# A change to a kernel

A Trainium2 kernel in raw Bass. Each change is traced through the code before it is run; then its result is given, and at the end why.

## The inputs

From the reference program:

~~~python
D_MODEL = 1024
BATCH = 1
SEQ = 256
DEPTH = 2
HEAD_DIM = 64
D_MIX = D_MODEL
RET_HEADS = D_MIX // 4 // HEAD_DIM
RET_W = RET_HEADS * HEAD_DIM
SWA_HEADS = D_MIX // 2 // HEAD_DIM
SWA_KV_HEADS = 2
SWA_GROUP = SWA_HEADS // SWA_KV_HEADS
SWA_W = SWA_HEADS * HEAD_DIM
SWA_KV_W = SWA_KV_HEADS * HEAD_DIM
CONV_CH = D_MIX - RET_W - SWA_W
CONV_GROUPS = 4
CONV_GROUP_DIM = CONV_CH // CONV_GROUPS
CONV_WIDTH = 31
WINDOW = 128
BLOCK = 128
RET_CHUNK = 128
ROPE_THETA = 500000.0
ROPE_DIM = HEAD_DIM // 4
RET_ROPE_THETA = 10000.0
D_FF = 256 * ((8 * D_MODEL // 3 + 255) // 256)
N_EXPERTS = 8
TOP_K = 2
D_FF_EXPERT = 7 * D_MODEL // 2
EPS = 1e-6
NEG_INF = -1e30
N_DENSE = (DEPTH + 1) // 2
N_MOE = DEPTH // 2
D_IN = 4 * RET_W + SWA_W + 2 * SWA_KV_W + 2 * CONV_CH
SPLITS = [RET_W, 2 * RET_W, 3 * RET_W, 4 * RET_W, 4 * RET_W + SWA_W,
          4 * RET_W + SWA_W + SWA_KV_W, 4 * RET_W + SWA_W + 2 * SWA_KV_W]
_drawn_inputs = setup_inputs
def setup_inputs(seed: int = 0) -> dict:
    key = jax.random.key(seed)
    ks = jax.random.split(key, 24)
    f32 = jnp.float32
    def nrm(k, shape, scale):
        return jax.random.normal(k, shape, f32) * scale
    return {
        "x": nrm(ks[0], (BATCH, SEQ, D_MODEL), 1.0),
        "norm_mix_g": 1.0 + nrm(ks[1], (DEPTH, D_MODEL), 0.02),
        "w_in": nrm(ks[2], (DEPTH, D_MODEL, D_IN), D_MODEL ** -0.5),
        "ret_gn_g": 1.0 + nrm(ks[3], (DEPTH, RET_W), 0.02),
        "attn_sinks": nrm(ks[4], (DEPTH, SWA_HEADS), 0.5),
        "conv_dw_w": nrm(ks[5], (DEPTH, CONV_WIDTH, CONV_CH), CONV_WIDTH ** -0.5),
        "conv_dw_b": nrm(ks[6], (DEPTH, CONV_CH), 0.02),
        "conv_ln_g": 1.0 + nrm(ks[7], (DEPTH, CONV_CH), 0.02),
        "conv_ln_b": nrm(ks[8], (DEPTH, CONV_CH), 0.02),
        "conv_pw_w": nrm(ks[9], (DEPTH, CONV_GROUPS, CONV_GROUP_DIM, CONV_GROUP_DIM), CONV_GROUP_DIM ** -0.5),
        "w_out": nrm(ks[10], (DEPTH, D_MIX, D_MODEL), D_MIX ** -0.5),
        "norm_ffn_g": 1.0 + nrm(ks[11], (DEPTH, D_MODEL), 0.02),
        "ffn_w_gate": nrm(ks[12], (N_DENSE, D_MODEL, D_FF), D_MODEL ** -0.5),
        "ffn_w_up": nrm(ks[13], (N_DENSE, D_MODEL, D_FF), D_MODEL ** -0.5),
        "ffn_w_down": nrm(ks[14], (N_DENSE, D_FF, D_MODEL), D_FF ** -0.5),
        "moe_router": nrm(ks[15], (N_MOE, D_MODEL, N_EXPERTS), D_MODEL ** -0.5),
        "moe_w_gate": nrm(ks[16], (N_MOE, N_EXPERTS, D_MODEL, D_FF_EXPERT), D_MODEL ** -0.5),
        "moe_w_up": nrm(ks[17], (N_MOE, N_EXPERTS, D_MODEL, D_FF_EXPERT), D_MODEL ** -0.5),
        "moe_w_down": nrm(ks[18], (N_MOE, N_EXPERTS, D_FF_EXPERT, D_MODEL), D_FF_EXPERT ** -0.5),
        "final_norm_g": 1.0 + nrm(ks[19], (D_MODEL,), 0.02),
    }
def setup_inputs(seed=0):
    import zlib
    import numpy as np
    out = dict(_drawn_inputs(seed))
    spreads = {}
    factors = {'ret_gn_g': 13.156,
     'attn_sinks': 8.801,
     'conv_ln_b': 3.444,
     'final_norm_g': 22.808,
     'conv_dw_b': 2.795,
     'conv_ln_g': 4.72,
     'norm_ffn_g': 3.585}
    for name, (base, spread) in spreads.items():
        noise = np.random.default_rng([zlib.crc32(name.encode()), seed]).standard_normal(out[name].shape)
        drawn = base * np.exp(spread * noise) if base else spread * noise
        out[name] = __import__('jax').numpy.asarray(drawn.astype(out[name].dtype))
    for name, factor in factors.items():
        out[name] = (out[name] * factor).astype(out[name].dtype)
    return out
~~~

## The kernel

This version passes the check below. Parts that the changes do not touch are left out, as marked.

~~~python
from contextlib import ExitStack
import numpy as np
import concourse.bass as bass
from concourse import mybir
F32 = mybir.dt.float32
F32R = mybir.dt.float32r
BF16 = mybir.dt.bfloat16
I32 = mybir.dt.int32
ALU = mybir.AluOpType
ACT = mybir.ActivationFunctionType
AX = mybir.AxisListType.X
P = 128
SEQ, DM = 256, 1024
DEPTH = 2
NT = SEQ // P
KD = DM // P
HD = 64
RH, RW = 4, 256
SH, SG = 8, 4
CC, CW = 256, 31
NC_CH = CC // P
FF = 2816
FE = 3584
NE = 8
EPS = 1e-6
# ... lines 26 to 30 left out
WIN_UNITS, WOUT_UNITS = 9, 4
MIX_UNITS = WIN_UNITS + WOUT_UNITS
FC = FF // 256
EC = FE // 512
FFN_BASE = MIX_UNITS
MIX_BASE = [0, MIX_UNITS + 3 * FC]
MOE_BASE = MIX_BASE[1] + MIX_UNITS
# ... lines 38 to 43 stand in the diff
               ("ret_cos", NT * 32), ("ret_sin", NT * 32), ("swa_cos", NT * 8), ("swa_sin", NT * 8),
               ("decay", RH * 384), ("band", 2 * P), ("rev8", NE), ("idx8", NE)):
    CONST[_n] = (_at, _w)
    _at += _w
NCONST = _at
def shape_constants():
    c = np.zeros((P, NCONST), np.float32)
    def put(name, value):
        a, w = CONST[name]
        c[:, a:a + w] = np.asarray(value, np.float32).reshape(-1, w)
# ... lines 54 to 58 left out
    put("slot0", np.tile(p, (P, 1)))
    put("slot1", np.tile(p + P, (P, 1)))
    for name, theta, half in (("ret", 10000.0, 32), ("swa", 500000.0, 8)):
        inv = (1.0 / (np.float32(theta) ** (np.arange(half, dtype=np.float32) / np.float32(half)))).astype(np.float32)
        ang = np.arange(SEQ, dtype=np.float32)[:, None] * inv[None, :]
        for f, g in (("cos", np.cos), ("sin", np.sin)):
            put(f"{name}_{f}", g(ang).astype(np.float32).reshape(NT, P, half).transpose(1, 0, 2))
# ... lines 66 to 72 stand in the diff
    put("idx8", np.tile(np.arange(NE), (P, 1)))
    return c
def trunk(nc, t_in, out):
    ctx = ExitStack()
    with ctx:
        def sb(name, shape, dt=F32):
            return ctx.enter_context(nc.sbuf_tensor(name, shape, dt))
# ... lines 80 to 91 left out
        t_hi = sb("t_hi", [P, KD, SEQ], F32R)
        t_lo = sb("t_lo", [P, KD, SEQ], F32R)
# ... lines 94 to 97 left out
        work = sb("work", [P, NT * 1792])
# ... lines 99 to 103 left out
        conv = sb("conv", [P, NC_CH, SEQ])
        conv_sq = sb("conv_sq", [P, NC_CH, SEQ])
        conv_rstd = sb("conv_rstd", [P, SEQ])
        pw = sb("pw", [P, NC_CH, P])
        scores = [h[:, :, :].rearrange("p t n -> p (t n)")[:, 0:1536], sb("scores1", [P, 1536])[:, :]]
        ident_bf = sb("ident_bf", [P, P], BF16)
        band_bf = sb("band_bf", [P, 2 * P], BF16)
        probs_t = sb("probs_t", [P, SG, 384])
        sq_t = sb("sq_t", [P, SG, SEQ])
# ... lines 113 to 119 stand in the diff
        small = sb("small", [P, 256])
        table = sb("table", [P, 4], I32)
        h_t = work[:, 0:KD * SEQ].rearrange("p (k n) -> p k n", k=KD)
# ... lines 123 to 132 stand in the diff
            return const[:, a:a + w]
        ident, before, ones, mean = (const_ap(n) for n in ("ident", "before", "ones", "mean"))
        raw_loaded = [sem(f"raw_loaded{i}") for i in range(RAW)]
        hi_done, lo_done, multiplied = sem("hi_done"), sem("lo_done"), sem("multiplied")
        vec_step, act_step, pool_step = sem("vec_step"), sem("act_step"), sem("pool_step")
        const_loaded, router_loaded = sem("const_loaded"), sem("router_loaded")
# ... lines 139 to 142 left out
        x_updated = sem("x_updated")
        sq_summed, ms_done, rms_done = sem("sq_summed"), sem("ms_done"), sem("rms_done")
        h_normed = sem("h_normed")
        h_turned, t_hi_done, t_lo_done = sem("h_turned"), sem("t_hi_done"), sem("t_lo_done")
        stored = sem("stored")
        names = """chan_loaded chan_turned chan_done sinks_loaded pw_loaded pw_zeroed pads_zeroed
            gate_done glu_done z_copied conv_done conv_mean conv_centred conv_squared conv_var conv_var_eps
# ... lines 150 to 156 stand in the diff
        logits_made, top_two, second_exp, chosen, ranked, routed, table_made = (
            sem(n) for n in "logits_made top_two second_exp chosen ranked routed table_made".split())
        picks_made, x_gathered, x_hi, x_lo, g_turned, g_copied, y_copied, scattered, x_final = (
            sem(n) for n in "picks_made x_gathered x_hi x_lo g_turned g_copied y_copied scattered x_final".split())
# ... lines 161 to 163 left out
        def load_unit(sp, c, turn, source, split_dims=None):
            if not (isinstance(turn, int) and c + 6 * turn < RAW):
                sp.wait_ge(lo_done, u_count(c - RAW, turn))
            dst = raw[:, c % RAW, :].rearrange("p (k n) -> p k n", k=source.shape[1])
            sp.dma_start(dst, source).then_inc(raw_loaded[c % RAW], 16)
        def split_hi(act, c, turn):
            act.wait_ge(raw_loaded[c % RAW], 16 * (turn + (c // RAW + 1)))
            if not (isinstance(turn, int) and c + 6 * turn < SPLIT):
                act.wait_ge(multiplied, u_count(c - SPLIT, turn))
            act.activation(w_hi[:, c % SPLIT, :], raw[:, c % RAW, :], ACT.Copy).then_inc(hi_done, 1)
        def split_lo(dve, c, turn):
            dve.wait_ge(hi_done, u_count(c, turn))
            dve.tensor_tensor(w_lo[:, c % SPLIT, :], raw[:, c % RAW, :], w_hi[:, c % SPLIT, :].bitcast(F32),
                              ALU.subtract).then_inc(lo_done, 1)
        def unit(c, k):
            return [w[:, c % SPLIT, :].rearrange("p (k n) -> p k n", k=k) for w in (w_hi, w_lo)]
# ... lines 180 to 186 stand in the diff
        def tokens2(b):
            return b[:, :].rearrange("p (t n) -> p t n", t=2)
        HI_LO = ((0, 0), (0, 1), (1, 0))
        win_v = [t_in["w_in"][l].rearrange("(k p) n -> p k n", p=P) for l in range(DEPTH)]
        wout_v = [t_in["w_out"][l].rearrange("(k p) n -> p k n", p=P) for l in range(DEPTH)]
        fg_v, fu_v = (t_in[n][0].rearrange("(k p) n -> p k n", p=P) for n in ("ffn_w_gate", "ffn_w_up"))
        fd_v = t_in["ffn_w_down"][0].rearrange("(k p) n -> p k n", p=P)
        eg_v, eu_v, ed_v = (t_in[n][0].rearrange("e (k p) n -> p e k n", p=P)
                            for n in ("moe_w_gate", "moe_w_up", "moe_w_down"))
# ... lines 196 to 202 stand in the diff
        def _(sp):
            def load_layer_vectors(l):
                s = S[l]
                if l:
                    sp.wait_ge(S[0]["chan_turned"], 1)
                    sp.wait_ge(S[0]["y_lo_done"], 8)
                sp.dma_start(chan_rows[0:CW, :], t_in["conv_dw_w"][l]).then_inc(s["chan_loaded"], 16)
                for r, n in enumerate(("conv_dw_b", "conv_ln_g", "conv_ln_b", "ret_gn_g")):
                    sp.dma_start(chan_rows[CW + r:CW + r + 1, :], t_in[n][l:l + 1, :]).then_inc(s["chan_loaded"], 16)
                sp.dma_start(sinks[:, :], t_in["attn_sinks"][l:l + 1, :].broadcast_to([P, SH])).then_inc(s["sinks_loaded"], 16)
                sp.wait_ge(s["pw_zeroed"], 1)
                for g in range(4):
                    a = 64 * (g % 2)
                    sp.dma_start(pw[a:a + 64, g // 2, a:a + 64], t_in["conv_pw_w"][l, g]).then_inc(s["pw_loaded"], 16)
            def load_mixer(l, first, last):
# ... lines 218 to 227 stand in the diff
                sp.dma_start(gain_rows[n * KD:(n + 1) * KD, :], g.rearrange("(k p) -> k p", p=P)).then_inc(gain_loaded, 16)
            sp.dma_start(const[:, :], t_in["constants"]).then_inc(const_loaded, 16)
            load_mixer(0, 0, 2)
# ... lines 231 to 235 left out
            with sp.Fori(0, (FC - 1) // 2) as it:
                for j in range(2):
                    a = c + 2 + 3 * j
                    cols = bass.ds(it * 512 + (256 + 256 * j), 256)
                    load_unit(sp, a, it, fg_v[:, :, cols])
                    load_unit(sp, a + 1, it, fd_v[:, bass.ds(it * 4 + 2 * j, 2), :])
                    load_unit(sp, a + 2, it, fu_v[:, :, cols])
            load_unit(sp, c + 3 * FC - 1, 0, fd_v[:, 2 * (FC - 1):2 * FC, :])
            load_layer_vectors(1)
            load_mixer(1, 0, MIX_UNITS)
            sp.wait_ge(S[1]["y_lo_done"], 8)
            sp.dma_start(router, t_in["moe_router"][0].rearrange("(k p) e -> p k e", p=P)).then_inc(router_loaded, 16)
            def load_item(e, turn):
                c = MOE_BASE
                def pair(c, turn, view, chunk, rows):
                    for k in range(2):
                        if rows:
                            source = view[:, e, bass.ds(chunk * 4 + 2 * k, 2), :]
# ... lines 254 to 267 left out
            sp.wait_ge(logits_made, 1)
            sp.dma_start(gain_last, t_in["final_norm_g"].unsqueeze(0).broadcast_to([P, DM])).then_inc(last_gain_loaded, 16)
            sp.wait_ge(table_made, 1)
# ... lines 271 to 275 left out
            for t in range(NT):
                sp.wait_ge(h_normed, 8 + t + 1)
                sp.dma_start(out_v[:, t, :], h[:, t, :]).then_inc(stored, 16)
            sp.wait_ge(stored, 16 * NT)
        @block.gpsimd
        def _(pool):
# ... lines 282 to 286 left out
            def rope(heads, first, half, tab, done):
                view = z[:, :, first:first + heads * HD].rearrange("p t (h d) -> p t h d", d=HD)
                cos, sin = (const_ap(f"{tab}_{f}").rearrange("p (t d) -> p t d", t=NT) for f in ("cos", "sin"))
                a, b = (r[:, 0:heads * half].rearrange("p (h d) -> p h d", d=half) for r in (rope_a, rope_b))
                for t in range(NT):
# ... lines 292 to 299 left out
                    pool.tensor_tensor(x2, x2, a, ALU.add).then_inc(done, 1)
# ... lines 301 to 326 left out
            def make_picks(e, n, slots):
# ... lines 328 to 340 left out
                for t in range(NT):
                    pool.tensor_scalar(pick_g[:, t, :], slots, mine[:, t:t + 1], mine[:, 2 + t:3 + t],
                                       ALU.is_equal, ALU.mult).then_inc(picks_made, 1)
# ... lines 344 to 354 left out
        def _(act):
            def sum_squares(t, part, first, width):
                act.activation(h[:, t, first:first + width], x[:, t, first:first + width], ACT.Square,
                               accum_out=squares[:, t, part:part + 1]).then_inc(sq_summed, 1)
            def turn_h(n):
                dst = h_t if n == 3 else t_hi
                for b in range(4):
                    act.wait_ge(h_turned, 4 * n + b + 1)
                    for k in range(2 * b, 2 * b + 2):
                        act.activation(dst[:, k, :], bank[4 + b][:, (k % 2) * 256:(k % 2 + 1) * 256], ACT.Copy,
                                       scale=gain_cols[:, n * KD + k:n * KD + k + 1]).then_inc(t_hi_done, 1)
            def round_y(l, k, src, scale=None):
                for i in range(2):
                    act.activation(t_hi[:, k + i, :], src[:, i * 256:(i + 1) * 256], ACT.Copy,
                                   scale=scale[i] if scale else 1.0).then_inc(S[l]["y_hi_done"], 1)
            def mixer(l):
                s = S[l]
                c = MIX_BASE[l]
                def copy_turned():
                    for b in range(3):
                        act.wait_ge(s["sq_turned"], b + 1)
                        if b < 2:
                            act.activation(sq_t[:, 2 * b:2 * b + 2, :], tokens2(bank[4 + b]),
                                           ACT.Copy).then_inc(s["sqt_copied"], 1)
                        else:
                            act.activation(sk_t[:, :], bank[6][:, 0:256], ACT.Copy).then_inc(s["sqt_copied"], 1)
                def exps(g):
                    act.wait_ge(s["score_max"], g + 1)
                    for i in range(2):
                        for p in range(SG):
                            n = g * 8 + i * 4 + p
                            act.activation(score_view(g, p, i), score_bank(g, p, i), ACT.Exp, scale=HD ** -0.5,
                                           bias=small[:, 32 + n:33 + n],
                                           accum_out=small[:, 48 + n:49 + n]).then_inc(s["probs_made"], 1)
                    act.activation(small[:, 96 + 8 * g:104 + 8 * g], small[:, 112 + 8 * g:120 + 8 * g],
                                   ACT.Exp).then_inc(s["sink_exp"], 1)
                def copy_probs(g):
# ... lines 392 to 398 stand in the diff
                               ACT.Copy).then_inc(s["chan_done"], 1)
                for q in range(WIN_UNITS):
# ... lines 401 to 406 stand in the diff
                    elif q > 1:
                        b = WIN_ORDER[q]
                        dst, src = z[:, :, b * 256:(b + 1) * 256], tokens2(bank[q % 2])
                        if b in (4, 5):
# ... lines 411 to 448 stand in the diff
            act.wait_ge(gain_turned, 1)
            act.activation(gain_cols[:, :], bank[2][:, 0:4 * KD], ACT.Copy).then_inc(gain_done, 1)
            act.wait_ge(gain_done, 1)
            split_hi(act, 0, 0)
# ... lines 453 to 456 left out
            def act_gate(c, turn, m):
                act.wait_ge(multiplied, u_count(c, turn))
# ... lines 459 to 461 left out
            def round_ffn(m):
                act.wait_ge(hid_made, m + 1)
                act.activation(act_hi[:, :], hid[:, :], ACT.Copy).then_inc(hid_hi, 1)
# ... lines 465 to 478 left out
            for t in range(NT):
                for i in range(2):
                    act.wait_ge(x_updated, 4 + 2 * t + i + 1)
# ... lines 482 to 493 left out
            def round_hid(m):
                act.wait_ge(hid_turned, m + 1)
                act.activation(act_hi[:, :], bank[2][:, :], ACT.Copy).then_inc(hid_hi, 1)
# ... lines 497 to 547 left out
        def _(dve):
# ... lines 549 to 553 left out
            def norm(n):
# ... lines 555 to 559 left out
                dve.tensor_scalar(small[:, 2:4].unsqueeze(2), total, 1.0 / DM, EPS, ALU.mult, ALU.add).then_inc(ms_done, 1)
# ... lines 561 to 569 left out
            def turn_h(n):
                for b in range(4):
                    dve.wait_ge(t_hi_done, KD * n + 2 * b + 2)
# ... lines 573 to 577 left out
            def rest_y(l, k, src, n, scale=None):
                for i in range(2):
                    dve.wait_ge(S[l]["y_hi_done"], n + 2)
                    o, a, b = t_lo[:, k + i, :], src[:, i * 256:(i + 1) * 256], t_hi[:, k + i, :].bitcast(F32)
                    if scale:
                        ins = dve.scalar_tensor_tensor(out=o, in0=a, scalar=scale[i], in1=b, op0=ALU.mult, op1=ALU.subtract)
                    else:
                        ins = dve.tensor_tensor(o, a, b, ALU.subtract)
                    ins.then_inc(S[l]["y_lo_done"], 1)
            def mixer(l):
                s = S[l]
                c = MIX_BASE[l]
                taps = [(k, i) for k in range(CW) for i in range(NC_CH)]
                def tap(k, i):
                    v, w = glu[:, i, k:k + SEQ], chan[:, i, k:k + 1]
                    if k == 0:
                        ins = dve.tensor_scalar(conv[:, i, :], v, w, chan[:, i, CW:CW + 1], ALU.mult, ALU.add)
                    else:
                        dve.wait_ge(s["conv_done"], (k - 1) * NC_CH + i + 1)
# ... lines 597 to 602 stand in the diff
                    top = small[:, 176 + 8 * g:184 + 8 * g]
                    for k, v in enumerate((a, b)):
                        link(dve.tensor_reduce(top[:, 4 + 2 * k:6 + 2 * k], tokens2(v), AX, ALU.max))
                    link(dve.tensor_reduce(top[:, 0:4], last[:, :].rearrange("p (h n) -> p h n", h=SG), AX, ALU.max))
                    own = sinks[:, g * SG:(g + 1) * SG].unsqueeze(1).broadcast_to([P, 2, SG])
                    dve.wait_ge(s["sinks_loaded"], 16)
                    top = top.rearrange("p (i h) -> p i h", i=2)
                    link(dve.scalar_tensor_tensor(out=top, in0=top, scalar=HD ** -0.5, in1=own, op0=ALU.mult, op1=ALU.max))
                    neg = small[:, 32 + 8 * g:40 + 8 * g].rearrange("p (i h) -> p i h", i=2)
                    link(dve.tensor_scalar(neg, top, -1.0, None, ALU.mult))
                    dve.tensor_tensor(small[:, 112 + 8 * g:120 + 8 * g].rearrange("p (i h) -> p i h", i=2), own,
                                      neg, ALU.add).then_inc(s["score_max"], 1)
                def scale_probs(g):
                    dve.wait_ge(s["probs_made"], 8 * g + 8)
                    dve.wait_ge(s["sink_exp"], g + 1)
                    r = small[:, 160 + 8 * g:168 + 8 * g]
                    link(dve.tensor_tensor(r, small[:, 48 + 8 * g:56 + 8 * g], small[:, 96 + 8 * g:104 + 8 * g], ALU.add))
                    link(dve.reciprocal(r, r))
                    for i in range(2):
                        v = (scores[g][:, 0:1024] if i else scores[g][:, 1024:1536]).rearrange("p (h n) -> p h n", h=SG)
                        dve.tensor_tensor(v, v, r[:, 4 * i:4 * i + 4].unsqueeze(2).broadcast_to([P, SG, v.shape[2]]),
                                          ALU.mult).then_inc(s["probs_scaled"], 1)
                for q in range(WIN_UNITS):
                    split_lo(dve, c + q + 2, 0)
                    if q == 1:
                        dve.wait_ge(s["gate_done"], 1)
                        dve.wait_ge(multiplied, c + 2)
                        dve.wait_ge(S[0]["pads_zeroed"], 1)
# ... lines 631 to 665 stand in the diff
                link(dve.tensor_reduce(mu, o, AX, ALU.add))
                link(dve.tensor_scalar(mu, mu, 1.0 / HD, None, ALU.mult))
                link(dve.tensor_tensor(ret_o[:, :, :], o, wide(mu), ALU.subtract))
# ... lines 669 to 671 left out
                dve.tensor_scalar(rstd, var, 1.0 / HD, EPS, ALU.mult, ALU.add).then_inc(s["ret_var"], 1)
                dve.wait_ge(s["ret_std"], 1)
                link(dve.tensor_tensor(ret_o[:, :, :], ret_o[:, :, :], wide(rstd), ALU.mult))
# ... lines 675 to 687 stand in the diff
            turn_h(0)
            split_lo(dve, 1, 0)
            mixer(0)
            norm(1)
            turn_h(1)
            def make_hid(c, turn, m, up):
                dve.wait_ge(multiplied, u_count(c, turn))
# ... lines 695 to 698 left out
                dve.tensor_tensor(hid[:, :], gact[:, :], up[:, :], ALU.mult).then_inc(hid_made, 1)
# ... lines 700 to 716 left out
            dve.wait_ge(multiplied, c + 3 * FC)
            dve.wait_ge(x_updated, 4)
            for t in range(NT):
                for i in range(2):
                    v = x[:, t, i * 512:(i + 1) * 512]
                    dve.tensor_tensor(v, v, bank[4 + 2 * t + i][:, :], ALU.add).then_inc(x_updated, 1)
# ... lines 723 to 837 left out
        def _(pe):
# ... lines 839 to 853 left out
            def rows_by_weights(dst, c, turn):
                w = unit(c, KD)
                for t in range(NT):
                    for k in range(KD):
                        for a, b in HI_LO:
                            ins = pe.matmul(dst[:, t * 256:(t + 1) * 256], (t_hi, t_lo)[a][:, k, t * P:(t + 1) * P],
                                            w[b][:, k, :], start=(k == 0 and (a, b) == (0, 0)),
                                            stop=(k == KD - 1 and (a, b) == (1, 0)))
                ins.then_inc(multiplied, 1)
            def weights_by_rows(dst, c, turn, arrived=None):
# ... lines 864 to 872 left out
                ins.then_inc(multiplied, 1)
            def mixer(l):
# ... lines 875 to 901 left out
                                ins.then_inc(s["score_made"], 1)
                def turn_probs(g):
                    pe.wait_ge(s["probs_scaled"], 2 * g + 2)
# ... lines 905 to 929 stand in the diff
                        pe.wait_ge(s["gate_done"], 1)
                    elif q == 3:
                        pe.wait_ge(s["glu_done"], 1)
                    elif q > 3:
                        pe.wait_ge(s["z_copied"], q - 3)
# ... lines 935 to 940 left out
                    if q == 5:
                        turn_attention()
                    elif q == 6:
# ... lines 944 to 981 stand in the diff
                    for t in range(NT):
# ... lines 983 to 994 stand in the diff
            turn_rows(0)
            turn_channels(0)
            mixer(0)
# ... lines 998 to 1002 left out
            def ffn_down(c, turn, m, last=False):
                pe.wait_ge(lo_done, u_count(c, turn))
# ... lines 1005 to 1013 left out
                ins.then_inc(multiplied, 1)
            pe.wait_ge(lo_done, c + 1)
# ... lines 1016 to 1018 left out
            pe.wait_ge(lo_done, c + 2)
            weights_by_rows(bank[2], c + 1, 0)
            with pe.Fori(0, (FC - 1) // 2) as it:
                for j in range(2):
                    a, m = c + 2 + 3 * j, it * 2 + (1 + j)
                    pe.wait_ge(lo_done, u_count(a, it))
# ... lines 1025 to 1027 left out
                    pe.wait_ge(lo_done, u_count(a + 2, it))
# ... lines 1029 to 1035 left out
            pe.wait_ge(router_loaded, 16)
            for k in range(KD):
                pe.wait_ge(t_hi_done, 3 * KD + k + 1)
# ... lines 1039 to 1147 left out
def kernel(**inputs):
# ... lines 1149 to 1153 left out
    t_in = {n[3:]: nc.dram_tensor(n, a.shape, mybir.dt.from_np(a.dtype), kind="ExternalInput").ap()
# ... lines 1155 to 1158 left out
~~~

## The check

Each version is built for the chip and then run in the instruction-level simulator with its race detector on. The run must end, and the outputs must be finite and agree with the reference within bounds. A version can fail by a data race, a semaphore race, a deadlock, NaN or inf, wrong values, a read of memory that it has not written, or a refusal by the build. The simulator fills memory that was never written with NaN and refuses most reads of bytes that still belong to an earlier tile.

## Change 1, to the kernel above

~~~diff
--- before.py
+++ after.py
@@ -38,6 +38,7 @@
 ITEM = 6 * EC
 assert ITEM % TURN == 0
 WIN_ORDER = [8, 7, 4, 5, 6, 0, 1, 2, 3]
+RET_HEADS = (0, 2, 1, 3)
 CONST = {}
 _at = 0
 for _n, _w in (("ident", P), ("mean", P), ("ones", P), ("before", P), ("slot0", P), ("slot1", P),
@@ -66,7 +67,8 @@
     lg = np.log(1.0 - 2.0 ** (-5.0 - np.arange(RH)))
     rel = np.arange(SEQ)[None, :] - p[:, None]
     near = np.where(rel[None] >= 0, np.exp(np.maximum(rel, 0)[None] * lg[:, None, None]), 0.0) * HD ** -0.5
-    put("decay", np.concatenate([near, near[:, :, :P]], 2).transpose(1, 0, 2))
+    near = near[list(RET_HEADS)].transpose(1, 0, 2)
+    put("decay", np.concatenate([near.reshape(P, -1), near[:, :, :P].reshape(P, -1)], 1))
     i, j = p[:, None], p[None, :]
     put("band", np.concatenate([np.where(j > i, 0.0, NEG), np.where(j <= i, 0.0, NEG)], 1) * HD ** 0.5)
     put("rev8", np.tile(NE - np.arange(NE), (P, 1)))
@@ -113,7 +115,7 @@
         sk_t = sb("sk_t", [P, SEQ])
         rq_t = sb("rq_t", [P, 2, SEQ])
         rk_t = sb("rk_t", [P, 2, SEQ])
-        ret_s = sb("ret_s", [P, RH, 384])
+        ret_s = sb("ret_s", [P, RH * 384])
         ret_o = sb("ret_o", [P, NT * RH, HD])
         rope_a = sb("rope_a", [P, 512])
         rope_b = sb("rope_b", [P, 512])
@@ -123,10 +125,10 @@
         y_exp = work[:, 0:DM]
         gain_last = work[:, DM:2 * DM]
         router = work[:, 2560:2560 + KD * NE].rearrange("p (k e) -> p k e", k=KD)
-        pick = ret_s[:, 0, 0:256].rearrange("p (t n) -> p t n", t=NT)
-        pick_g = ret_s[:, 1, 0:256].rearrange("p (t n) -> p t n", t=NT)
-        pick_gt = ret_s[:, 2, 0:256]
-        mine = ret_s[:, 3, 0:4]
+        pick = ret_s[:, 0:256].rearrange("p (t n) -> p t n", t=NT)
+        pick_g = ret_s[:, 256:512].rearrange("p (t n) -> p t n", t=NT)
+        pick_gt = ret_s[:, 512:768]
+        mine = ret_s[:, 768:772]
         bank = [ctx.enter_context(nc.psum_tensor(f"bank{i}", [P, 512], F32)) for i in range(8)]
         def const_ap(name):
             a, w = CONST[name]
@@ -150,7 +152,7 @@
             conv_std conv_scaled conv_act conv_mixed swa_roped ret_roped sq_turned sqt_copied score_made
             score_max probs_made sink_exp probs_scaled probs_turned probs_copied attended rq_turned
             rqt_copied ret_scored ret_decayed ret_attended ret_gate ret_var ret_std ret_normed ret_turned
-            y_hi_done y_lo_done""".split()
+            y_hi_done y_lo_done out_made far_taps""".split()
         S = [{n: sem(f"{n}_{l}") for n in names} for l in range(DEPTH)]
         gate_acted, hid_made, hid_hi, hid_lo = sem("gate_acted"), sem("hid_made"), sem("hid_hi"), sem("hid_lo")
         hid_turned = sem("hid_turned")
@@ -180,7 +182,11 @@
         def score_view(g, p, i):
             return scores[g][:, p * 256:(p + 1) * 256] if i else scores[g][:, 1024 + p * P:1024 + (p + 1) * P]
         SCORE_BANKS = ([4, 5, 6], [7, 2, 3])
-        RET_BANKS = (5, 6, 2, 3)
+        PROB_BANKS = ([4, 5, 6], [7, 0, 1])
+        RET_BANKS = (5, 2, 3)
+        ATTENDED = (4, 6)
+        OUT_BANKS = (0, 1, 4, 6)
+        OUT_ORDER = (1, 2, 3, 0)
         def score_bank(g, p, i):
             a, b, c = SCORE_BANKS[g]
             return bank[(a, b)[p // 2]][:, (p % 2) * 256:(p % 2 + 1) * 256] if i else bank[c][:, p * P:(p + 1) * P]
@@ -196,7 +202,7 @@
         x_v = t_in["x"][0].rearrange("(t p) n -> p t n", p=P)
         out_v = out[0].rearrange("(t p) n -> p t n", p=P)
         gains = [t_in[n][l] for l in range(DEPTH) for n in ("norm_mix_g", "norm_ffn_g")]
-        PARTS = [1, WOUT_UNITS, 2, WOUT_UNITS, 1]
+        PARTS = [1, 2, 2, 2, 1]
         SUMMED = [NT * sum(PARTS[:n + 1]) for n in range(5)]
         block = ctx.enter_context(nc.Block())
         @block.sync
@@ -218,10 +224,11 @@
                 c = MIX_BASE[l]
                 for q in range(first, last):
                     if q < WIN_UNITS:
-                        view, b = win_v[l], WIN_ORDER[q]
+                        b = WIN_ORDER[q]
+                        load_unit(sp, c + q, 0, win_v[l][:, :, b * 256:(b + 1) * 256])
                     else:
-                        view, b = wout_v[l], q - WIN_UNITS
-                    load_unit(sp, c + q, 0, view[:, :, b * 256:(b + 1) * 256])
+                        b = OUT_ORDER[q - WIN_UNITS]
+                        load_unit(sp, c + q, 0, wout_v[l][:, 2 * b:2 * b + 2, :])
             for t in range(NT):
                 sp.dma_start(x[:, t, :], x_v[:, t, :]).then_inc(x_loaded[t], 16)
             for n, g in enumerate(gains):
@@ -392,7 +399,7 @@
                     for b in range(3):
                         act.wait_ge(s["probs_turned"], 3 * g + b + 1)
                         act.activation(probs_t[:, :, b * P:(b + 1) * P],
-                                       bank[SCORE_BANKS[g][b]][:, :].rearrange("p (h n) -> p h n", h=SG),
+                                       bank[PROB_BANKS[g][b]][:, :].rearrange("p (h n) -> p h n", h=SG),
                                        ACT.Copy).then_inc(s["probs_copied"], 1)
                 act.wait_ge(s["chan_turned"], 1)
                 act.activation(chan[:, :, 0:35], bank[3][:, 0:72].rearrange("p (c n) -> p c n", c=2)[:, :, 0:35],
@@ -401,6 +408,8 @@
                     split_hi(act, c + q + 2, 0)
                     if q == 6:
                         copy_turned()
+                    elif q > 6:
+                        exps(q - 7)
                     act.wait_ge(multiplied, c + q + 1)
                     if q == 0:
                         act.activation(gact[:, :], bank[0][:, :], ACT.Sigmoid).then_inc(s["gate_done"], 1)
@@ -411,38 +420,36 @@
                             dst = z[:, :, 1024:1536].rearrange("p t (h g d) -> p t h g d", g=2, d=HD)[:, :, :, b - 4, :]
                             src = src.rearrange("p t (h d) -> p t h d", d=HD)
                         act.activation(dst, src, ACT.Copy).then_inc(s["z_copied"], 1)
-                    if q == 7:
-                        exps(0)
                 split_hi(act, c + WIN_UNITS + 2, 0)
                 copy_probs(0)
-                exps(1)
-                act.wait_ge(s["attended"], 1)
-                round_y(l, 2, bank[4])
                 for b in range(2):
                     act.wait_ge(s["rq_turned"], b + 1)
-                    act.activation((rq_t, rk_t)[b][:, :, :], tokens2(bank[5 + b]), ACT.Copy).then_inc(s["rqt_copied"], 1)
+                    act.activation((rq_t, rk_t)[b][:, :, :], tokens2(bank[2 + b]), ACT.Copy).then_inc(s["rqt_copied"], 1)
+                for g in range(2):
+                    act.wait_ge(s["attended"], g + 1)
+                    if g == 0:
+                        copy_probs(1)
+                    round_y(l, 2 + 2 * g, bank[ATTENDED[g]])
                 act.wait_ge(s["conv_centred"], 1)
                 act.activation(conv_sq[:, :, :], conv[:, :, :], ACT.Square).then_inc(s["conv_squared"], 1)
-                copy_probs(1)
-                act.wait_ge(s["attended"], 2)
-                round_y(l, 4, bank[7])
                 act.wait_ge(s["conv_var_eps"], 1)
                 act.activation(conv_rstd[:, :], conv_rstd[:, :], ACT.Sqrt).then_inc(s["conv_std"], 1)
                 act.activation(tokens2(gact), z[:, :, 768:1024], ACT.Silu).then_inc(s["ret_gate"], 1)
+                split_hi(act, c + WIN_UNITS + 3, 0)
                 act.wait_ge(s["conv_scaled"], 1)
                 for i in range(NC_CH):
                     act.activation(conv_sq[:, i, :], conv[:, i, :], ACT.Silu, bias=chan[:, i, CW + 2:CW + 3],
                                    scale=chan[:, i, CW + 1:CW + 2]).then_inc(s["conv_act"], 1)
                 act.wait_ge(s["conv_mixed"], 1)
-                round_y(l, 6, bank[1])
+                round_y(l, 6, bank[3])
                 act.wait_ge(s["ret_turned"], 1)
+                split_hi(act, c + WIN_UNITS + 4, 0)
                 round_y(l, 0, bank[5], [chan[:, i, CW + 3:CW + 4] for i in range(2)])
-                for q in range(WOUT_UNITS):
-                    if q:
-                        split_hi(act, c + WIN_UNITS + q + 2, 0)
-                    act.wait_ge(x_updated, 8 * l + q + 1)
-                    for t in range(NT):
-                        sum_squares(t, q, q * 256, 256)
+                split_hi(act, c + WIN_UNITS + 5, 0)
+                for t in range(NT):
+                    for i in range(2):
+                        act.wait_ge(x_updated, 8 * l + 2 * t + i + 1)
+                        sum_squares(t, i, i * 512, 512)
             for t in range(NT):
                 act.wait_ge(x_loaded[t], 16)
                 sum_squares(t, 0, 0, DM)
@@ -597,6 +604,9 @@
                         ins = dve.scalar_tensor_tensor(out=conv[:, i, :], in0=v, scalar=w, in1=conv[:, i, :],
                                                        op0=ALU.mult, op1=ALU.add)
                     ins.then_inc(s["conv_done"], 1)
+                def some_taps(n):
+                    for _ in range(min(n, len(taps))):
+                        tap(*taps.pop(0))
                 def score_max(g):
                     a, b, last = (bank[k] for k in SCORE_BANKS[g])
                     dve.wait_ge(s["score_made"], 3 * g + 3)
@@ -631,35 +641,36 @@
                         dve.tensor_tensor(glu[:, :, CW - 1:], tokens2(bank[1]), tokens2(gact), ALU.mult).then_inc(s["glu_done"], 1)
                         dve.wait_ge(s["glu_done"], 1)
                         dve.wait_ge(s["chan_done"], 1)
-                    if q >= 7:
-                        score_max(q - 7)
-                    for _ in range((0, 8, 8, 8, 8, 8, 8, 4, 4)[q]):
-                        tap(*taps.pop(0))
-                while taps:
-                    tap(*taps.pop(0))
+                    if q == 7:
+                        score_max(0)
+                        score_max(1)
+                    some_taps((0, 4, 7, 7, 7, 7, 7, 2, 6)[q])
                 scale_probs(0)
+                scale_probs(1)
                 split_lo(dve, c + WIN_UNITS + 2, 0)
+                some_taps(6)
+                rest_y(l, 2, bank[ATTENDED[0]], 0)
+                for i, b in enumerate(RET_BANKS):
+                    dve.wait_ge(s["ret_scored"], (1, 2, 4)[i])
+                    dve.tensor_tensor(ret_s[:, i * 512:(i + 1) * 512], bank[b][:, :],
+                                      const_ap("decay")[:, i * 512:(i + 1) * 512], ALU.mult).then_inc(s["ret_decayed"], 1)
+                rest_y(l, 4, bank[ATTENDED[1]], 2)
+                some_taps(62)
                 dve.wait_ge(s["conv_mean"], 1)
                 dve.wait_ge(s["conv_done"], CW * NC_CH)
-                dve.tensor_tensor(conv[:, :, :], conv[:, :, :], bank[0][:, 0:256].unsqueeze(1).broadcast_to([P, 2, 256]),
+                dve.tensor_tensor(conv[:, :, :], conv[:, :, :], bank[7][:, 0:256].unsqueeze(1).broadcast_to([P, 2, 256]),
                                   ALU.subtract).then_inc(s["conv_centred"], 1)
-                scale_probs(1)
-                rest_y(l, 2, bank[4], 0)
                 dve.wait_ge(s["conv_var"], 1)
-                dve.tensor_scalar(conv_rstd[:, :], bank[0][:, 256:512], EPS, None, ALU.add).then_inc(s["conv_var_eps"], 1)
-                rest_y(l, 4, bank[7], 2)
+                dve.tensor_scalar(conv_rstd[:, :], bank[7][:, 256:512], EPS, None, ALU.add).then_inc(s["conv_var_eps"], 1)
                 dve.wait_ge(s["conv_std"], 1)
                 link(dve.reciprocal(conv_rstd[:, :], conv_rstd[:, :]))
                 dve.wait_ge(s["conv_centred"], 1)
                 dve.tensor_tensor(conv[:, :, :], conv[:, :, :], conv_rstd[:, :].unsqueeze(1).broadcast_to([P, 2, 256]),
                                   ALU.mult).then_inc(s["conv_scaled"], 1)
-                decay = const_ap("decay").rearrange("p (h n) -> p h n", h=RH)
-                for i, b in enumerate(RET_BANKS):
-                    dve.wait_ge(s["ret_scored"], i + 1)
-                    dve.tensor_tensor(ret_s[:, i, :], bank[b][:, 0:384], decay[:, i, :], ALU.mult).then_inc(s["ret_decayed"], 1)
-                rest_y(l, 6, bank[1], 4)
+                split_lo(dve, c + WIN_UNITS + 3, 0)
+                rest_y(l, 6, bank[3], 4)
                 dve.wait_ge(s["ret_attended"], 1)
-                o = bank[6][:, :].rearrange("p (g d) -> p g d", d=HD)
+                o = bank[2][:, :].rearrange("p (g d) -> p g d", d=HD)
                 mu, var, rstd = (small[:, a:a + 8] for a in (128, 144, 136))
                 def wide(v):
                     return v.unsqueeze(2).broadcast_to([P, NT * RH, HD])
@@ -675,13 +686,16 @@
                 dve.wait_ge(s["ret_gate"], 1)
                 dve.tensor_tensor(ret_o[:, :, :], ret_o[:, :, :], gact[:, :].rearrange("p (g d) -> p g d", d=HD),
                                   ALU.mult).then_inc(s["ret_normed"], 1)
+                split_lo(dve, c + WIN_UNITS + 4, 0)
                 rest_y(l, 0, bank[5], 6, [chan[:, i, CW + 3:CW + 4] for i in range(2)])
-                for q in range(WOUT_UNITS):
-                    if q:
-                        split_lo(dve, c + WIN_UNITS + q + 2, 0)
-                    dve.wait_ge(multiplied, c + WIN_UNITS + q + 1)
-                    v = x[:, :, q * 256:(q + 1) * 256]
-                    dve.tensor_tensor(v, v, tokens2(bank[q % 2]), ALU.add).then_inc(x_updated, 1)
+                split_lo(dve, c + WIN_UNITS + 5, 0)
+                for n, b in enumerate(OUT_BANKS):
+                    if n < 3:
+                        dve.wait_ge(s["out_made"], n + 1)
+                    else:
+                        dve.wait_ge(multiplied, c + MIX_UNITS)
+                    v = x[:, n // 2, (n % 2) * 512:(n % 2 + 1) * 512]
+                    dve.tensor_tensor(v, v, bank[b][:, :], ALU.add).then_inc(x_updated, 1)
             norm(0)
             split_lo(dve, 0, 0)
             dve.wait_ge(gain_done, 1)
@@ -905,25 +919,42 @@
                     for b in range(3):
                         for p in range(SG):
                             v = score_view(g, p, 0) if b == 0 else score_view(g, p, 1)[:, (b - 1) * P:b * P]
-                            ins = pe.transpose(bank[SCORE_BANKS[g][b]][:, p * P:(p + 1) * P], v, ident)
+                            ins = pe.transpose(bank[PROB_BANKS[g][b]][:, p * P:(p + 1) * P], v, ident)
                         ins.then_inc(s["probs_turned"], 1)
                 def attend(g):
                     pe.wait_ge(s["probs_copied"], 3 * g + 3)
                     v = z[:, :, 1664 + g * HD:1664 + (g + 1) * HD]
                     for p in range(SG):
-                        o = bank[SCORE_BANKS[g][0]][64 * (p % 2):64 * (p % 2) + 64, (p // 2) * 256:(p // 2 + 1) * 256]
+                        o = bank[ATTENDED[g]][64 * (p % 2):64 * (p % 2) + 64, (p // 2) * 256:(p // 2 + 1) * 256]
                         pe.matmul(o, v[:, 0, :], probs_t[:, p, 0:256], start=True, stop=False)
                         ins = pe.matmul(o[:, P:], v[:, 1, :], probs_t[:, p, 256:384], start=False, stop=True)
                     ins.then_inc(s["attended"], 1)
                 def turn_retention():
                     pe.wait_ge(s["ret_roped"], 2)
+                    pe.wait_ge(s["probs_made"], 16)
                     for b in range(2):
                         for k in range(2):
                             for t in range(NT):
                                 f = b * 256 + k * P
-                                ins = pe.transpose(bank[5 + b][:, k * 256 + t * P:k * 256 + (t + 1) * P], z[:, t, f:f + P],
+                                ins = pe.transpose(bank[2 + b][:, k * 256 + t * P:k * 256 + (t + 1) * P], z[:, t, f:f + P],
                                                    ident)
                         ins.then_inc(s["rq_turned"], 1)
+                def project(q):
+                    pe.wait_ge(lo_done, c + WIN_UNITS + q + 1)
+                    pe.wait_ge(s["y_lo_done"], max(4, 2 * q + 2))
+                    w = unit(c + WIN_UNITS + q, 2)
+                    for n, b in enumerate(OUT_BANKS):
+                        t, i = n // 2, n % 2
+                        for f in range(2):
+                            k = 2 * OUT_ORDER[q] + f
+                            for u, v in HI_LO:
+                                ins = pe.matmul(bank[b][:, :], (t_hi, t_lo)[u][:, k, t * P:(t + 1) * P],
+                                                w[v][:, f, i * 512:(i + 1) * 512], start=(q == 0 and f == 0 and (u, v) == (0, 0)),
+                                                stop=(q == 3 and f == 1 and (u, v) == (1, 0)), skip_group_check=True)
+                        if n == 3:
+                            ins.then_inc(multiplied, 1)
+                        elif q == 3:
+                            ins.then_inc(s["out_made"], 1)
                 for q in range(WIN_UNITS):
                     pe.wait_ge(lo_done, c + q + 1)
                     if q == 2:
@@ -944,38 +975,51 @@
                         score(0)
                         score(1)
                 turn_probs(0)
+                turn_retention()
+                pe.wait_ge(s["z_copied"], 7)
+                turn_probs(1)
+                attend(0)
+                pe.wait_ge(s["rqt_copied"], 2)
+                for b in range(4):
+                    if b == 3:
+                        pe.wait_ge(s["ret_scored"], 3)
+                    for n in (0, 1):
+                        p = RET_HEADS[2 * (b % 2) + n]
+                        q, k = (v[64 * (p % 2):64 * (p % 2) + 64, p // 2, :] for v in (rq_t, rk_t))
+                        if b < 2:
+                            o, k = bank[RET_BANKS[b]][:, n * 256:(n + 1) * 256], k[:, 0:P]
+                        else:
+                            n += 2 * (b % 2)
+                            o, k, q = bank[RET_BANKS[2]][:, n * P:(n + 1) * P], k[:, P:], q[:, P:]
+                        ins = pe.matmul(o, k, q, start=True, stop=True)
+                    ins.then_inc(s["ret_scored"], 1)
+                attend(1)
+                pe.wait_ge(s["ret_decayed"], 3)
+                for t in range(NT):
+                    for i in range(RH):
+                        o = bank[2][:, (t * RH + i) * HD:(t * RH + i + 1) * HD]
+                        v = z[:, :, 512 + i * HD:512 + (i + 1) * HD]
+                        n = RET_HEADS.index(i)
+                        ins = pe.matmul(o, ret_s[:, n * 256 + t * P:n * 256 + (t + 1) * P], v[:, 0, :], start=True,
+                                        stop=(t == 0))
+                        if t:
+                            ins = pe.matmul(o, ret_s[:, 1024 + n * P:1024 + (n + 1) * P], v[:, 1, :], start=False, stop=True)
+                ins.then_inc(s["ret_attended"], 1)
+                project(0)
                 pe.wait_ge(s["conv_done"], CW * NC_CH)
-                pe.wait_ge(s["z_copied"], 7)
                 for i in range(NC_CH):
-                    ins = pe.matmul(bank[0][:, 0:256], mean, conv[:, i, :], start=(i == 0), stop=(i == 1))
+                    ins = pe.matmul(bank[7][:, 0:256], mean, conv[:, i, :], start=(i == 0), stop=(i == 1))
                 ins.then_inc(s["conv_mean"], 1)
-                attend(0)
-                turn_retention()
+                project(1)
                 pe.wait_ge(s["conv_squared"], 1)
                 for i in range(NC_CH):
-                    ins = pe.matmul(bank[0][:, 256:512], mean, conv_sq[:, i, :], start=(i == 0), stop=(i == 1))
+                    ins = pe.matmul(bank[7][:, 256:512], mean, conv_sq[:, i, :], start=(i == 0), stop=(i == 1))
                 ins.then_inc(s["conv_var"], 1)
-                turn_probs(1)
-                attend(1)
-                pe.wait_ge(s["rqt_copied"], 2)
-                for i, b in enumerate(RET_BANKS):
-                    q, k = (v[64 * (i % 2):64 * (i % 2) + 64, i // 2, :] for v in (rq_t, rk_t))
-                    pe.matmul(bank[b][:, 0:256], k[:, 0:P], q, start=True, stop=True)
-                    pe.matmul(bank[b][:, 256:384], k[:, P:], q[:, P:], start=True, stop=True).then_inc(s["ret_scored"], 1)
                 pe.wait_ge(s["conv_act"], 2)
                 pe.wait_ge(s["pw_loaded"], 16 * 4)
                 for i in range(NC_CH):
-                    ins = pe.matmul(bank[1][:, i * 256:(i + 1) * 256], pw[:, i, :], conv_sq[:, i, :], start=True, stop=True)
+                    ins = pe.matmul(bank[3][:, i * 256:(i + 1) * 256], pw[:, i, :], conv_sq[:, i, :], start=True, stop=True)
                 ins.then_inc(s["conv_mixed"], 1)
-                pe.wait_ge(s["ret_decayed"], RH)
-                for t in range(NT):
-                    for i in range(RH):
-                        o = bank[6][:, (t * RH + i) * HD:(t * RH + i + 1) * HD]
-                        v = z[:, :, 512 + i * HD:512 + (i + 1) * HD]
-                        ins = pe.matmul(o, ret_s[:, i, t * P:(t + 1) * P], v[:, 0, :], start=True, stop=(t == 0))
-                        if t:
-                            ins = pe.matmul(o, ret_s[:, i, 256:384], v[:, 1, :], start=False, stop=True)
-                ins.then_inc(s["ret_attended"], 1)
                 pe.wait_ge(s["ret_normed"], 1)
                 flat = ret_o[:, :, :].rearrange("p g d -> p (g d)")
                 for k in range(2):
@@ -983,12 +1027,8 @@
                         ins = pe.transpose(bank[5][:, k * 256 + t * P:k * 256 + (t + 1) * P],
                                            flat[:, t * 256 + k * P:t * 256 + (k + 1) * P], ident)
                 ins.then_inc(s["ret_turned"], 1)
-                pe.wait_ge(s["y_lo_done"], 8)
-                for q in range(WOUT_UNITS):
-                    pe.wait_ge(lo_done, c + WIN_UNITS + q + 1)
-                    if q >= 2:
-                        pe.wait_ge(x_updated, 8 * l + q - 1)
-                    rows_by_weights(bank[q % 2], c + WIN_UNITS + q, 0)
+                project(2)
+                project(3)
             pe.wait_ge(const_loaded, 16)
             pe.wait_ge(gain_loaded, 16 * 4)
             pe.transpose(bank[2][:, 0:4 * KD], gain_rows[:, :], ident[0:4 * KD, 0:4 * KD]).then_inc(gain_turned, 1)
~~~

### Trace

1. Hunks in order.
- `RET_HEADS=(0,2,1,3)` is new.
- The decay table becomes a 1024-wide part in RET_HEADS order, then a 512-wide part.
- `ret_s` is flat, 1536 wide. `pick`, `pick_g`, `pick_gt` and `mine` are flat slices of it.
- Semaphores `out_made` and `far_taps` are added per layer.
- `PROB_BANKS`, `RET_BANKS=(5,2,3)`, `ATTENDED=(4,6)`, `OUT_BANKS=(0,1,4,6)` and `OUT_ORDER=(1,2,3,0)` are set.
- `PARTS` becomes [1,2,2,2,1].
- w_out is loaded by pairs of row blocks.
- ACT: probabilities are copied from PROB_BANKS, exps move, rounds and splits are reordered, and sums are over 512 columns.
- DVE: taps are redistributed, decay is done in three bank-wide ops, and output adds go by bank.
- PE: `project(q)` accumulates across four units in four banks, and the tail is reordered.

2. Decay layout. `near[list(RET_HEADS)].transpose(1,0,2)` is (128,4,256). It flattens to 1024, and the 128-column heads add 512, so 1536 = RH*384, the CONST width. Bank 5 holds p=0,2 (columns 0:512), bank 2 holds p=1,3 (512:1024). Bank 3 gets b=2 at n=0,1 and b=3 at n=2,3, in RET_HEADS order. Far keys 128+p with queries 128.. give the same rel as the first 128 columns. The reader uses `RET_HEADS.index(i)`: head 1 gives n=2, so columns 512:768 and 1280:1408. This agrees.

3. Aliases of `ret_s`: 0:256, 256:512, 512:768, 768:772, disjoint, with the old shapes. `mine[:, 2+t:3+t]` ends at 4. Total size is unchanged. Per-layer semaphore names go from 44 to 46, so 92 over two layers. The other named ones number some dozens, under the 256 that the Trainium skill gives. `far_taps` is never waited on.

4. Do the exps block the loop? ACT at q=7 does `split_hi(c+9)`, then exps(0) waits score_max 1. DVE at q=7 does `split_lo(c+9)`, then `score_max(0)` and `score_max(1)`, needing score_made 3 and 6. PE makes those at q=6 after ACT's `copy_turned()` at its q=6, which precedes ACT's multiplied wait. ACT at q=8 needs score_max 2, already made. PE at q=8 needs lo_done c+9, given by DVE at q=6, and z_copied 5, given by ACT at q=6. No cycle.

5. Taps: 0+4+7*5+2+6 = 47, then 6 makes 53, then `some_taps(62)` takes the remaining 9. 62 = CW*NC_CH. Each tap still waits for its predecessor on conv_done.

6. Banks 2 and 3 in `turn_retention`: exps(1) read them, and `pe.wait_ge(s["probs_made"], 16)` closes that. The score_max reads precede the exps through score_max. For turn_probs(1) into 7,0,1: bank 7 was read by exps(1), covered by probs_scaled 4. Banks 0 and 1 held units q=8 and q=7, covered by `pe.wait_ge(s["z_copied"], 7)` (q=2..8 make seven).

7. attend(0) writes bank 4 after probs_copied 3. probs_t is overwritten by copy_probs(1) only after `act.wait_ge(s["attended"], g + 1)` at g=0. attend(1) writes bank 6, whose copy was the third of the first group. ACT copies group 0, then rq/rk, then waits attended 1. PE issues turn_probs(0), turn_retention, turn_probs(1), attend(0), and none of these needs ACT's later work.

8. Row tiles in retention scores: could heads from partitions 0 and 64 write one bank together? Bank 5 gets heads 0,2 (both partition 0), bank 2 gets 1,3 (both 64). Bank 3 gets both kinds, but `if b == 3: pe.wait_ge(s["ret_scored"], 3)` waits for completion of b=2. The Trainium skill warns that two row tiles writing one bank collide, and this wait separates them. Banks 2 and 3 were freed by rqt_copied 2, bank 5 by probs_copied 3. DVE reads bank 3 only at ret_scored 4.

9. Retention output into bank 2 follows ret_decayed 3, which is three increments. Each 64-column group completes before the next start, so a cleared bit harms nothing.

10. Four open groups in `project`. start is true only at q=0, f=0, (0,0), once for each of banks 0,1,4,6. The skill says a start clears a whole bank's bits. Between projects PE writes bank 7 (conv mean, variance), bank 3 (pointwise) and bank 5 (transpose), none of them an OUT bank. Entry to project(0): banks 0,1 were last read by copy_probs(1), covered by probs_copied 6 in attend(1). Banks 4,6 were read by round_y and rest_y, covered by `max(4, 2*q+2)` = 4. Waits for q=1,2,3 are 4,6,8. With OUT_ORDER the k pairs are 2-3, 4-5, 6-7, 0-1, and rest_y runs 2,4,6,0: every slice is ready in time.

11. Weight shapes: source `wout_v[l][:, 2b:2b+2, :]` is [128,2,1024] = 2048 elements, as for eight by 256. `unit(...,2)` gives the same view, read at `[:, f, i*512:(i+1)*512]`. `k = 2 * OUT_ORDER[q] + f` matches the loaded rows.

12. Tail banks. Bank 7 mean: copy_probs(1) is done. The variance write waits conv_squared, after DVE's mean read through conv_centred. Bank 3 pointwise: the decay read is covered by ret_decayed 3. Bank 5 likewise. Bank 2 stays with the retention result until DVE has read it.

13. Split slots. The line that defines SPLIT is left out. The passing code splits c+11 before any w_out unit is multiplied, so at least three slots exist. Taking three: split c+12 needs project(0), c+13 needs project(1), c+14 needs project(2). ACT does c+12 after ret_gate; PE's project(0) needs only y_lo_done 4 and lo_done c+10. ACT does c+13 after ret_turned, which follows project(1) on PE. ACT does c+14 after round_y(0); project(2) needs y_lo_done 6 and lo_done c+12, both already supplied. More slots only relax this.

14. DVE in the tail: taps, conv_mean (PE after project(0)), centred, conv_var (PE after project(1), lo_done c+11 from q=8), eps, std, scaled, split_lo(c+12) with hi from ACT, rest_y(6) after pointwise, ret stats, normed, split_lo(c+13). ACT's hi for c+13 follows ret_turned, which needs only ret_normed. Then rest_y(0) gives 8, project(3) runs, and split_lo(c+14) follows project(2). No cycle. The producer of `ret_std` is left out and does not stand in ACT's printed mixer, before or after, so the change does not remove it.

15. Output. out_made goes 1,2,3 for banks 0,1,4 at q=3; bank 6 uses multiplied c+13 = c+MIX_UNITS. Each project raises multiplied once. x_updated gains four per mixer; ACT waits 8l+2t+i+1, in DVE's n order. Sums: two parts per t, matching PARTS 2 at norms 1 and 3; FFN already adds 512-wide halves. The body of norm is left out, as are any further uses of `ret_s`.

16. t_hi writes by round_y follow attended 1, issued after unit 8's matmuls; the skill says matmuls complete in program order. Layer 1 vectors still wait y_lo_done 8, after the last chan and pw reads.

17. Weighing: no fault was found. The riskiest new access is project(0) starting groups in banks 4 and 6 while attention results are drained there; `pe.wait_ge(s["y_lo_done"], max(4, 2 * q + 2))` closes it. Next is bank 3's mixed row tiles, closed by the ret_scored 3 wait. Residual risk lies in left-out lines. The forecast is a pass.

Verdict before the run: it passes the check (chance of passing: 88 in 100).

### Result

The version deadlocked.

~~~text
DeadlockException: Deadlock detected!
simulate(): machine quiescent with 60 timeline(s) still parked — deadlock:
  core 0 I-1078: parked on SemWait { wait: SyncWait { sync_type: semaphore, id: 105, ant_name: Some("raw_loaded5"), wait_mode: sem_ge_imm, wait_value: Some(160), wait_reg: None }, receive_overhead_ns: 4 }
  core 0 I-191: parked on SemWait { wait: SyncWait { sync_type: semaphore, id: 220, ant_name: Some("y_lo_done_1"), wait_mode: sem_ge_imm, wait_value: Some(8), wait_reg: None }, receive_overhead_ns: 0 }
  core 0 I-2130: parked on SemWait { wait: SyncWait { sync_type: semaphore, id: 106, ant_name: Some("hi_done"), wait_mode: sem_ge_imm, wait_value: Some(60), wait_reg: None }, receive_overhead_ns: 7 }
[cut]
~~~

## Trying a fix

The message is cut after three of 60 parked timelines, but those three close a cycle. Layer 1 has `MIX_BASE[1]` = 13 + 33 = 46, so `c + WIN_UNITS + 4` is unit 59, the first expert unit. `raw_loaded5` at 160 is ACT's load wait for it (ten turns; `RAW` is likely 6), and `hi_done` at 60 is DVE's wait in `split_lo`. SP queues expert loads behind `sp.wait_ge(S[1]["y_lo_done"], 8)`. The eighth increment comes from `rest_y(l, 0, ...)`, after `round_y(l, 0, ...)`, yet the change put the unit 59 split before both calls. Steps 13 and 14 never traced its load. The last rounding and remainder must precede that split on both engines. Removing SP's wait instead would endanger the z bytes that `router` likely reuses in `work`.

~~~diff
--- before.py
+++ after.py
@@ -444,6 +444,6 @@
                 round_y(l, 6, bank[3])
                 act.wait_ge(s["ret_turned"], 1)
+                round_y(l, 0, bank[5], [chan[:, i, CW + 3:CW + 4] for i in range(2)])
                 split_hi(act, c + WIN_UNITS + 4, 0)
-                round_y(l, 0, bank[5], [chan[:, i, CW + 3:CW + 4] for i in range(2)])
                 split_hi(act, c + WIN_UNITS + 5, 0)
                 for t in range(NT):
@@ -687,6 +687,6 @@
                 dve.tensor_tensor(ret_o[:, :, :], ret_o[:, :, :], gact[:, :].rearrange("p (g d) -> p g d", d=HD),
                                   ALU.mult).then_inc(s["ret_normed"], 1)
+                rest_y(l, 0, bank[5], 6, [chan[:, i, CW + 3:CW + 4] for i in range(2)])
                 split_lo(dve, c + WIN_UNITS + 4, 0)
-                rest_y(l, 0, bank[5], 6, [chan[:, i, CW + 3:CW + 4] for i in range(2)])
                 split_lo(dve, c + WIN_UNITS + 5, 0)
                 for n, b in enumerate(OUT_BANKS):
~~~

Both operands of the last y slices now come before unit 59, so SP passes its wait and loads it. `project(3)` reads unit c+12 and needs only `lo_done` c+13, already supplied; `project(2)` frees the slot for unit c+14. Every count stays the same and no space is added. The remaining risk is a fault later in layer 1 or in the expert part, which the deadlock kept from running and whose lines are mostly left out. Chance of passing: 89 in 100.

The patched version passed the check.

The run confirms that moving the unit 59 split behind the last rounding and remainder cures the deadlock; the patched version was not run on a chip. It gives up splitting unit c+13 ahead of them, in both layers. "must precede that split" is too strict. It holds only while SP issues the load of unit 59 behind its wait on `y_lo_done`; moving that load ahead of the wait is another place to mend, and so is a buffer of its own for `router`, if the wait guards only those bytes. "needs only `lo_done` c+13" omits `y_lo_done` 8. The `z` placement and the slot for c+14 rest on left-out lines.

## Why change 1 failed

The deciding rule comes from the code: a queue issues its DMAs in program order, so a wait in front of a load holds back every engine that consumes the loaded unit. If the increment that ends the wait lies behind that consumer, nothing can move.

Before the change, the split of unit 59 came in the w_out loop, after the y rounding and its remainder. The Trainium skill's page on debugging hangs lists unsatisfiable semaphore waits as a cause, so a chip would hang too (not run).

The trace in hindsight. Step 14 went wrong with "No cycle": it followed DVE, ACT and PE but never SP. It took "ACT's hi for c+13 follows ret_turned, which needs only ret_normed". `split_hi` first waits on `raw_loaded[c % RAW]`, so a load by SP is needed too. Step 13 has the same gap: it tested c+13 against the split slots only.

No step noticed that c+13 lies outside a mixer of `MIX_UNITS` = 13 units and equals `MOE_BASE` in layer 1. No step visited the printed `sp.wait_ge(S[1]["y_lo_done"], 8)` between `load_mixer(1, 0, MIX_UNITS)` and `load_item`. Step 16 looked only at the layer vectors' wait on layer 0's `y_lo_done`, which is harmless, since it follows the FFN loads.

The patched version keeps SP's wait and puts the split back behind the increments that end it. The tap count of step 5 and the w_out split order of step 13 up to c+12 hold.

To carry over. When a split or other consumer of a prefetched unit moves ahead of a semaphore increment, compute the unit's absolute index for each layer. Then check that the loading queue does not wait on that increment, or on one that depends on it, before it issues the unit's load.
